# A change to a kernel

A Trainium2 kernel in Tile. Each change is traced through the code before it is run; then its result is given, and at the end why.

## The inputs

From the reference program:

~~~python
D_MODEL = 1024
BATCH = 1
SEQ = 256
DEPTH = 1
HEAD_DIM = 64
NSA_HEADS = D_MODEL // (2 * HEAD_DIM)
NSA_KV_GROUPS = max(1, NSA_HEADS // 4)
NSA_HPG = NSA_HEADS // NSA_KV_GROUPS
NSA_CMP_LEN = 32
NSA_CMP_STRIDE = 16
NSA_CMP_HID = 128
NSA_SEL_BLOCK = 64
NSA_SEL_TOP = 16
NSA_WINDOW = 512
NSA_Q_CHUNK = 64
MOBA_HEADS = D_MODEL // (2 * HEAD_DIM)
MOBA_BLOCK = 256
MOBA_TOP = 3
MOBA_Q_CHUNK = 32
N_EXPERTS = 32
TOP_K = 4
D_FF = 1024
SWIGLU_LIMIT = 7.0
SWIGLU_ALPHA = 1.702
MOE_BLOCK = 128
EPS = 1e-6
NEG = -1e30
FORCE_SCORE = 1e4
NSA_W = NSA_HEADS * HEAD_DIM
NSA_KV_W = NSA_KV_GROUPS * HEAD_DIM
MOBA_W = MOBA_HEADS * HEAD_DIM
MIX_W = NSA_W + MOBA_W
IN_WIDTHS = (NSA_W, NSA_KV_W, NSA_KV_W, NSA_KV_W, NSA_KV_W, NSA_KV_W, NSA_KV_W,
             3 * NSA_HEADS, MOBA_W, MOBA_W, MOBA_W)
IN_W = sum(IN_WIDTHS)
_gather_blocks = jax.vmap(jax.vmap(lambda blocks, idx: blocks[idx]))
DEPTH_2 = 2
N_META = 16
N_MIXERS = 2
SB_HEADS = 16
Q_BLOCK = 128
LRU_BLOCKS = 8
def setup_inputs(seed=0):
    out = dict(first_inputs(seed))
    for name, value in second_inputs(seed + 1).items():
        if name != "x":
            out[name + "_2"] = value
    return out
def setup_inputs(seed=0):
    import zlib
    import numpy as np
    out = dict(_drawn_inputs(seed))
    spreads = {}
    factors = {'ada_b': 2.932,
     'ln1_g': 8.0,
     'ln2_g': 4.435,
     'nsa_q_gain': 8.0,
     'nsa_k_gain': 8.0,
     'nsa_cmp_pos': 3.545,
     'moba_q_gain': 8.0,
     'moba_k_gain': 8.0,
     'router_b': 3.46,
     'exp_b1': 8.0,
     'exp_b2': 42.502,
     'norm_mix_2': 3.074,
     'lru_conv_b_2': 49.584,
     'lru_b_rg_2': 200.0,
     'lru_b_ig_2': 163.539,
     'norm_final_2': 23.533,
     'norm_mlp_2': 6.531}
    for name, (base, spread) in spreads.items():
        noise = np.random.default_rng([zlib.crc32(name.encode()), seed]).standard_normal(out[name].shape)
        drawn = base * np.exp(spread * noise) if base else spread * noise
        out[name] = jnp.asarray(drawn.astype(out[name].dtype))
    for name, factor in factors.items():
        out[name] = (out[name] * factor).astype(out[name].dtype)
    return out
~~~

## The kernel

This version passes the check below. Parts that the changes do not touch are left out, as marked.

~~~python
from contextlib import ExitStack
import numpy as np
import concourse.bass as bass
from concourse import mybir
F32 = mybir.dt.float32
F32R = mybir.dt.float32r
BF16 = mybir.dt.bfloat16
I32 = mybir.dt.int32
U32 = mybir.dt.uint32
AF = mybir.ActivationFunctionType
ALU = mybir.AluOpType
AX = mybir.AxisListType
ET = mybir.EngineType
PSUM = bass.MemoryType.PSUM
NEG = -1.0e30
EPS = 1e-6
S = 256
META = 16
NT = META + S
N_EXP = 32
N_WIDE = 2
N_FIRST = 2
LNEXP = "natural_log_exp_and_others"
def _consts():
    k = np.arange(128)
    a = np.arange(32)
    keep, once = {}, {}
    keep["ident"] = np.eye(128)
    keep["mean"] = np.full((128, 128), 1.0 / 1024)
    sel = np.zeros((128, 48))
# ... lines 31 to 69 left out
    once["keyrow"] = np.tile(ko, (128, 1))
# ... lines 71 to 73 left out
    once["caprow"] = np.tile(np.where(a < N_EXP - N_WIDE, 64.0, 128.0), (128, 1))
# ... lines 75 to 101 left out
    return off, np.ascontiguousarray(np.concatenate(cols, axis=1)), np.ascontiguousarray(x0)
class Stream:
    def __init__(self, nc, raw, spl, depth, ahead, cut):
        self.nc, self.raw, self.spl = nc, raw, spl
        self.items, self.units, self.raws = [], [], []
        self.left, self.tiles, self.done = [], {}, {}
        self.base = self.n_load = self.n_split = self.n_get = self.n_raw = 0
        self.ahead, self.cut = ahead, cut
        self.limit = self.hold = None
        self.bufs = [(lambda: raw.tile([128, 2048], F32, name="wraw", tag="wraw"), None, -1)] * depth
    def widen(self, places, until):
        self.bufs = [(p, until, -1) for p in places] + self.bufs
# ... lines 114 to 138 left out
    def split_to(self, n):
        nc = self.nc
        while self.n_split < min(n, len(self.units) if self.hold is None else self.hold):
            u = self.n_split
            i, view = self.units[u]
            if i >= self.n_load:
                break
            src = view(self.tiles[i])
            w = self.spl.tile([128, 2, 1024], F32R, name="wsp", tag="wsp")
            hi, lo = w[:, 0], w[:, 1]
            sh = src.shape
            hv, lv, lr = hi, lo, hi.bitcast(F32)
            if len(sh) == 3:
                hv, lv, lr = (x.rearrange("p (a b) -> p a b", a=sh[1]) for x in (hv, lv, lr))
            elif len(sh) == 4:
                hv, lv, lr = (x.rearrange("p (a b c) -> p a b c", a=sh[1], b=sh[2]) for x in (hv, lv, lr))
            nc.scalar.copy(out=hv, in_=src)
            e = nc.gpsimd if self.cut[u % len(self.cut)] == "P" else nc.vector
            e.tensor_tensor(out=lv, in0=src, in1=lr, op=ALU.subtract)
            self.done[u] = (hi, lo)
            self.n_split += 1
            self.left[i] -= 1
            if self.left[i] == 0:
                del self.tiles[i]
                self.pump()
# ... lines 164 to 168 left out
    def get_raw(self):
        i = self.raws[self.n_raw]
        self.n_raw += 1
        def used():
            self.left[i] = 0
            del self.tiles[i]
            self.pump()
        return self.tiles[i], used
# ... lines 177 to 190 left out
class Ker:
    def __init__(self, ctx, tc, A, coff, tap=None):
        self.ctx, self.tc, self.nc, self.A = ctx, tc, tc.nc, A
# ... lines 194 to 196 left out
    def pool(self, name, bufs=1, space=None, ctx=None):
# ... lines 198 to 211 left out
    def later(self, f, now=False):
        self.soon.append(f)
        if now:
            self.flush()
    def flush(self, keep=0):
        while len(self.soon) > keep:
            self.soon.pop(0)()
# ... lines 219 to 221 left out
    def mm3(self, o, wh, wl, xh, xl, first, last):
        mm = self.nc.tensor.matmul
        mm(o, lhsT=wh, rhs=xh, start=first, stop=False)
        mm(o, lhsT=wh, rhs=xl, start=False, stop=False)
        mm(o, lhsT=wl, rhs=xh, start=False, stop=last)
    def rsqrt(self, out, ms, tmp, tmp2, e=None):
        nc = self.nc
        p = out.shape[0]
        v = e or nc.vector
        nc.scalar.activation(out=out, in_=ms, func=AF.Ln, bias=self.eps[:p])
        nc.vector.tensor_scalar(out=tmp2, in0=ms, scalar1=EPS, scalar2=None, op0=ALU.add)
        nc.scalar.activation(out=out, in_=out, func=AF.Exp, scale=-0.5)
        v.tensor_tensor(out=tmp, in0=out, in1=out, op=ALU.mult)
        v.tensor_tensor(out=tmp, in0=tmp, in1=tmp2, op=ALU.mult)
        v.tensor_scalar(out=tmp, in0=tmp, scalar1=-0.5, scalar2=1.5, op0=ALU.mult, op1=ALU.add)
        v.tensor_tensor(out=out, in0=out, in1=tmp, op=ALU.mult)
    def square_in(self, k, src, n):
        nc = self.nc
        if k == 0:
            self.ss = self.ps_m.tile([128, 512], F32, name="ss", tag="ss", bufs=1)
        sq = self.tmp.tile([128, NT], F32, name="sq", tag="sq")
        nc.scalar.activation(out=sq[:, :n], in_=src, func=AF.Square)
        ss = self.ss
        self.later(lambda: nc.tensor.matmul(ss[:, :n], lhsT=self.c("mean"), rhs=sq[:, :n], start=(k == 0), stop=(k == 7)),
                   k == 7)
    def ar(self, tag, shape, dt, name):
        return self.arena.tile(shape, dt, name=name, tag="ar_" + tag)
    def widen(self, tags, until):
        self.st.widen([lambda t=t: self.ar(t, [128, 2048], F32, "wraw_" + t) for t in tags], until)
    def widen_split(self, until):
        st = self.st
        st.widen([lambda: st.spl.tile([128, 2048], F32, name="wraw_s", tag="wsp") for _ in range(5)], until)
    def setup(self):
        nc, A = self.nc, self.A
# ... lines 256 to 262 left out
        def c(name):
            o, n = self.koff[name]
            return self.cst[:, o:o + n]
# ... lines 266 to 268 left out
        self.mod = self.vec[:, o:o + 48]
# ... lines 270 to 275 left out
    def queue_pre(self):
        A, st = self.A, self.st
        ada = A["ada_w"][0]
        def add_ada(s, q):
            st.add([(_v("p (k n) -> p k n", k=2),
                     ada[q * 256:q * 256 + 256, s * 1024:s * 1024 + 1024].rearrange("(k p) n -> p k n", p=128))], ["raw"])
        rest = [(s, q) for s in (2, 4, 3, 5) for q in range(4)]
        def more(n=1):
# ... lines 284 to 293 stand in the diff
            st.add([(lambda t, g=g: t.rearrange("p (k g r) -> p k g r", k=8, g=2)[:, :, g], src[:, :, g, c * 128:c * 128 + 128])
                    for g in range(2)],
                   [lambda t, m=m: t.rearrange("p (k g r) -> p k g r", k=8, g=2)[:, :, :, m * 64:m * 64 + 64]
                    for m in range(2)])
# ... lines 298 to 317 left out
            st.add([(lambda t, b=b: t.rearrange("p (k n) -> p k n", k=4)[64 * b:64 * b + 64],
                     wo[256 * b:256 * b + 256, cs].rearrange("(k p) n -> p k n", p=64)) for b in range(2)],
                   [lambda t, m=m: t.rearrange("p (k n) -> p k n", k=4)[:, :, m * 256:m * 256 + 256] for m in range(2)])
            more()
# ... lines 322 to 365 stand in the diff
            if not self.side or (self.side[0][0] and st.raws[st.n_raw] not in st.tiles):
                break
            self.side.pop(0)[1]()
    def dense_t(self, m, xh, xl, n, evac, naux=1):
        wh, wl = (x.rearrange("p (k m) -> p k m", k=8) for x in self.st.get())
        ps = self.ps_d.tile([128, 512], F32, name="dps", tag="dps")
# ... lines 372 to 380 left out
    def dense_v(self, xh, xl, evac):
        mm = self.nc.tensor.matmul
        ps = [self.ps_d.tile([128, 512], F32, name="dps", tag="dps") for _ in range(2)]
# ... lines 384 to 397 left out
    def pre(self):
        nc, A, tc = self.nc, self.A, self.tc
        h = self.h
        X = slice(META, NT)
        ident = self.c("ident")
        with ExitStack() as ctx:
            pp = self.pp = self.pool("pre", ctx=ctx)
            self.ps_m = self.pool("ps_m", 1, PSUM, ctx=ctx)
            pa = self.pa = self.pool("ps_a", 1, PSUM, ctx=ctx)
            self.ps_d = self.pool("ps_d", 2, PSUM, ctx=ctx)
            oncet = self.ar("s5", [128, 2048], F32, "once")
            once = oncet[:, 0:A["once"].shape[1]]
            vvt = self.vvt = self.ar("b1", [128, 2048], F32, "vvt")
            self.k0, self.k1 = vvt[:, 1536:2048], oncet[:, 1536:2048]
# ... lines 412 to 418 left out
            def oc(name):
                o, n = self.ooff[name]
                return once[:, o:o + n]
            self.oc = oc
            cond = self.cond = pp.tile([128, 8], F32, name="cond")
# ... lines 424 to 426 left out
            nc.scalar.activation(out=cond, in_=cv, func=AF.Exp, scale=-1.0)
            nc.vector.tensor_scalar(out=cond, in0=cond, scalar1=1.0, scalar2=None, op0=ALU.add)
            nc.vector.reciprocal(out=cond, in_=cond)
            nc.vector.tensor_tensor(out=cond, in0=cond, in1=cv, op=ALU.mult)
            self.spread = self.ar("sg", [32, 16, 64], F32, "spread")
            nc.gpsimd.tensor_copy(out=self.spread, in_=ident[0:32, 0:16].unsqueeze(2).to_broadcast([32, 16, 64]))
            self.identb = self.cp.tile([128, 128], BF16, name="identb")
# ... lines 434 to 487 stand in the diff
            for k in range(8):
                sh = self.mod[:, k:k + 1]
                nc.scalar.activation(out=hh[:, k], in_=xT[:, k], func=AF.Identity, bias=sh)
# ... lines 491 to 499 stand in the diff
            self.route()
    def side_to(self, left):
        while len(self.side) > left:
            self.side.pop(0)[1]()
    def mixer(self, H, L):
# ... lines 505 to 508 left out
        nc, pp, oc, pa = self.nc, self.pp, self.oc, self.pa
        h = self.h
        X = slice(META, NT)
        ident = self.c("ident")
        nop = lambda: None
        zs = [self.ar("r0", [128, 8, S], F32, "z")]
        alibi = self.ar("s6", [128, 8, 384], BF16, "alibi")
        gh = pp.tile([128, 8, 24], F32R, name="gh")
        gl = pp.tile([128, 8, 24], F32R, name="gl")
        self.split(gh, gl, wg)
        w2dd = pp.tile([128, 2, 64], F32, name="w2dd")
        nc.gpsimd.tensor_copy(out=w2dd, in_=w2k[:, 0].unsqueeze(1).to_broadcast([128, 2, 64]))
        gain8 = pp.tile([128, 2], F32, name="gain8")
        for j, nm in enumerate(("nsa_q_gain", "moba_q_gain")):
# ... lines 523 to 533 left out
        def hid_part(i, q):
            def go():
                if q == 0:
                    state["hid"] = *self.st.get_raw(), self.ps_m.tile([128, 512], F32, name="hid", tag="m")
                w1, used, ps = state["hid"]
                w1 = w1.rearrange("p (l h) -> p l h", l=16)
                for l in range(4 * q, 4 * q + 4):
                    nc.tensor.matmul(ps[:, 0:31], lhsT=w1[:, l], rhs=kc[i][:, l], start=(l == 0), stop=(l == 15))
                if q == 3:
                    used()
                    hidden(i, ps)
            return go
        def hidden(i, ps):
            x = pp.tile([128, 2, 16], F32, name=f"hx{i}")
            t = pp.tile([128, 32], F32, name=f"ht{i}")
            e = pp.tile([128, 32], F32, name=f"he{i}")
# ... lines 550 to 563 left out
            hid.append(xf)
        kcbd = pp.tile([128, 32], F32, name="kcbd")
        kr = pp.tile([128, 4, 32], F32, name="kr")
        hd = pp.tile([128, 4, 32], F32, name="hd")
        def ckeys():
            ps = self.ps_m.tile([128, 512], F32, name="kcp", tag="m")
# ... lines 570 to 590 left out
        def ev_norm(group, i, n):
            def evac(m, ps):
# ... lines 593 to 597 left out
                sel = oc("hsel")[:, 30 - 2 * i:62 - 2 * i]
# ... lines 599 to 607 left out
        def scaled(group, i, gain):
            def go():
                t = zs[group][:, i]
                ps = self.ps_m.tile([128, 512], F32, name="hb", tag="m")
                nc.tensor.matmul(ps[:, 0:S], lhsT=self.spread[:, 2 * i:2 * i + 2].rearrange("p a b -> p (a b)"),
                                 rhs=state[group, "r"][:, 0], start=True, stop=True)
                nc.vector.scalar_tensor_tensor(out=t, in0=t, scalar=gain, in1=ps[:, 0:S], op0=ALU.mult, op1=ALU.mult)
# ... lines 615 to 680 left out
        def attend(n, t, q, k, v, heads, g, first, last):
            p, pt = aps[:, n % 2], pts[:, n % 2]
            st = {}
            def scores():
# ... lines 685 to 701 left out
                rs = m[:, 2, 0:4].rearrange("p (c a) -> p c a", c=2)
                for a in range(2):
                    for c, (o, n) in enumerate(((0, 128), (128, 256))):
                        nc.scalar.activation(out=p[:, a, o:o + n], in_=sp[:, a, o:o + n], func=AF.Exp,
                                             bias=ng[:, c, a:a + 1], accum_out=rs[:, c, a:a + 1])
            def soft():
                m = st["m"]
                rs = m[:, 2, 0:4].rearrange("p (c a) -> p c a", c=2)
                nc.vector.reciprocal(out=m[:, 2, 0:4], in_=m[:, 2, 0:4])
                if g is not None:
                    nc.vector.tensor_tensor(out=rs, in0=rs, in1=g, op=ALU.mult)
                for a in range(2):
                    for c, (o, n) in enumerate(((0, 128), (128, 256))):
                        nc.vector.tensor_scalar(out=p[:, a, o:o + n], in0=p[:, a, o:o + n], scalar1=rs[:, c, a:a + 1],
                                                scalar2=None, op0=ALU.mult)
            def turn():
                for a in range(2):
                    tp = (self.ps_m if a else pa).tile([128, 512], F32, name="tp", tag="m" if a else "tp")
                    for b in range(3):
                        nc.tensor.transpose(tp[:, b * 128:b * 128 + 128], p[:, a, b * 128:b * 128 + 128], ident)
                    if a:
                        nc.vector.tensor_copy(out=pt[:, a], in_=tp[:, 0:384])
                    else:
                        nc.scalar.copy(out=pt[:, a], in_=tp[:, 0:384])
            def values():
                if first:
                    ots[t] = self.ps_m.tile([128, 512], F32, name="ot", tag="ot", bufs=1)
                ot = ots[t]
                if first == "c":
                    nc.tensor.matmul(ot[:, 0:S], lhsT=vcz[:, t].rearrange("p g d -> p (g d)"), rhs=ptc, start=True, stop=False)
                for b, (o, n, q0) in enumerate(((0, 256, 0), (256, 128, 128))):
                    for a in range(2):
                        nc.tensor.matmul(ot[64 * a:64 * a + 64, q0:S], lhsT=v(a, b), rhs=pt[:, a, o:o + n],
                                         start=(first is True and b == 0), stop=(last and b == 1))
                if last:
                    self.split(self.oh[:, t], self.ol[:, t], ot[:, 0:S])
# ... lines 738 to 740 left out
        for t in range(4):
            hd2 = (t, t + 4)
            ats.append(attend(2 * t, t, qn[:, t], ksel, lambda a, b: vsw[:, b, 64 * a:64 * a + 64], hd2, gate(1, t), "c", False))
            ats.append(attend(2 * t + 1, t, qn[:, t], kwin, lambda a, b: vsw[:, b, 128 + 64 * a:192 + 64 * a], hd2, gate(2, t),
                              None, True))
        for t in range(4):
            ats.append(attend(8 + t, 4 + t, qm[:, t], kmo[:, t],
# ... lines 748 to 750 left out
        for i in range(n + 2):
            if i == 8:
                n_nsa = len(steps)
            if i >= 2:
                steps.append(ats[i - 2][2])
            if i < n:
                steps.append(ats[i][0])
# ... lines 758 to 762 left out
            steps.append(end)
        self.bg = [cvals, cscores, nop, csoft, nop, cturn] + steps[:n_nsa]
        self.st.cut = "P"
# ... lines 766 to 773 left out
            self.bg += rest[:1] + norms[:1]
            rest, norms = rest[1:], norms[1:]
        self.bg += steps[n_nsa + 1:]
        for i in range(2):
# ... lines 778 to 785 stand in the diff
                wh, wl = (x.rearrange("p (k m) -> p k m", k=4) for x in self.st.get())
                for j in range(2):
                    m = 2 * u + j
                    ms = slice(j * 128, j * 128 + 128)
                    ps = self.ps_d.tile([128, 512], F32, name="dps", tag="dps")
# ... lines 791 to 796 left out
                            self.fill()
                    self.aux()
                    nc.vector.scalar_tensor_tensor(out=h[:, m, X], in0=ps[:, :S], scalar=g1[:, m:m + 1], in1=h[:, m, X],
                                                   op0=ALU.mult, op1=ALU.add)
# ... lines 801 to 807 stand in the diff
        self.b1 = self.ar("b1", [64, 2048], F32R, "b1")
        self.route_early()
        self.widen(("r0", "r1", "r2", "r3"), self.post_first)
        self.st.cut = "DP"
        w_out_half(4, self.route_tile)
    def route_early(self):
        nc, A, pp, oc = self.nc, self.A, self.pp, self.oc
        ident = self.c("ident")
        a2 = self.a2 = self.cp.tile([128, 8], F32, name="a2")
        nc.vector.scalar_tensor_tensor(out=a2, in0=self.mod[:, 32:40], scalar=1.0, in1=self.V8("ln2_g"),
# ... lines 818 to 820 left out
        self.rwa = pp.tile([128, 8, 32], F32, name="rwa")
        nc.vector.tensor_tensor(out=self.rwa, in0=rw, in1=a2.unsqueeze(2).to_broadcast([128, 8, 32]), op=ALU.mult)
    def tables(self):
        nc, pp, oc = self.nc, self.pp, self.oc
# ... lines 825 to 828 left out
        self.before, self.onesb = cast("before", BF16, pp), cast("ones", BF16, pp)
# ... lines 830 to 834 left out
    def route_bias(self):
        nc, pp, oc = self.nc, self.pp, self.oc
# ... lines 837 to 839 left out
        nc.vector.tensor_tensor(out=t, in0=rw, in1=self.mod[:, 24:32].unsqueeze(2).to_broadcast([128, 8, 32]), op=ALU.mult)
        u = self.xn[:, 0, 256:288]
        nc.vector.tensor_reduce(out=u, in_=t.rearrange("p k e -> p e k"), axis=AX.X, op=ALU.add)
        nc.vector.scalar_tensor_tensor(out=u[0:32], in0=self.c("ident")[0:32, 0:32], scalar=self.V("rb")[0:32], in1=u[0:32],
                                       op0=ALU.mult, op1=ALU.add)
        self.lgb = pp.tile([128, 32], F32, name="lgbs")
        def spread():
            ps = self.ps_m.tile([128, 512], F32, name="lgb", tag="m")
# ... lines 848 to 850 left out
    def route_tile(self, m):
        nc = self.nc
        x = self.h[:, m, META:NT]
        if m == 0:
            self.ms = self.pp.tile([128, 2, 4], F32, name="ms")
            self.xn = self.ar("s2", [128, 2, 1024], F32, "xn")
            self.lt = self.ps_m.tile([128, 512], F32, name="lt", tag="ss", bufs=1)
            nat = self.pa.tile([128, 2, 512], F32, name="nat", tag="sc")
            self.nat = [[nat[:, 0], nat[:, 1]],
                        [self.pa.tile([128, 512], F32, name="nat", tag="tp"),
                         self.ps_m.tile([128, 512], F32, name="nat", tag="ot", bufs=1)]]
        def products():
# ... lines 863 to 866 left out
            for c in range(2):
                nc.tensor.transpose(self.nat[c][m // 4][:, m % 4 * 128:m % 4 * 128 + 128], x[:, c * 128:c * 128 + 128],
                                    self.c("ident"))
            if m in (3, 6, 7):
                o, n = {3: (0, 512), 6: (0, 384), 7: (384, 128)}[m]
                for c in range(2):
                    nc.scalar.activation(out=self.xn[:, c, 512:512 + n], in_=self.nat[c][m // 4][:, o:o + n], func=AF.Square, scale=2.0 ** -5,
                                         accum_out=self.ms[:, c, m // 3:m // 3 + 1] if m < 7 else self.ms[:, c, 0:1])
        self.later(products, m == 7)
        if m == 4:
            nc.scalar.copy(out=self.b1, in_=self.b1a)
            nc.gpsimd.tensor_tensor(out=self.b1[32:64], in0=self.b1a[32:64], in1=self.b1[32:64].bitcast(F32), op=ALU.subtract)
            self.widen(("s6",), self.known - 8)
        self.aux()
# ... lines 881 to 887 stand in the diff
        h = self.h
        X = slice(META, NT)
        ident = self.c("ident")
        self.widen(("s0",), self.known)
# ... lines 892 to 896 left out
        ms = pp.tile([128, 2], F32, name="mst")
        nc.vector.tensor_reduce(out=ms, in_=self.ms[:, :, 0:3], axis=AX.X, op=ALU.add)
        self.rsqrt(rn[:, 0], ms, rn[:, 1], rn[:, 2])
        lg = pp.tile([128, 2, 32], F32, name="lg")
        for c in range(2):
            nc.vector.scalar_tensor_tensor(out=lg[:, c], in0=self.lt[:, 32 * c:32 * c + 32], scalar=rn[:, 0, c:c + 1],
                                           in1=self.lgb, op0=ALU.mult, op1=ALU.add)
        self.tap("lg", lg)
        self.h2h = self.ar("s3", [128, 2, 1024], F32R, "h2h")
        self.h2l = self.ar("s4", [128, 2, 1024], F32R, "h2l")
        xn = self.xn
        def rows(q, c, e):
            o = slice(q * 512, q * 512 + 512)
            r, hi, lo, x = rn[:, 0, c:c + 1], self.h2h[:, c, o], self.h2l[:, c, o], self.nat[c][q]
            if e is nc.scalar:
                e.activation(out=hi, in_=x, func=AF.Copy, scale=r)
            elif e is nc.vector:
                e.scalar_tensor_tensor(out=lo, in0=x, scalar=r, in1=hi.bitcast(F32), op0=ALU.mult, op1=ALU.subtract)
            else:
                nc.scalar.activation(out=xn[:, c, o], in_=x, func=AF.Copy, scale=r)
# ... lines 917 to 920 left out
        mx = pp.tile([128, 2, 8], F32, name="mx")
        ix = pp.tile([128, 2, 8], U32, name="ix")
        ixf = pp.tile([128, 2, 4], F32, name="ixf")
# ... lines 924 to 926 left out
        sel = pp.tile([128, 2, 32], BF16, name="sel")
# ... lines 928 to 936 left out
        nc.vector.tensor_tensor(out=eq, in0=iota[:, 0:32].unsqueeze(1).to_broadcast([128, 8, 32]),
                                in1=ixf.rearrange("p c j -> p (c j)").unsqueeze(2).to_broadcast([128, 8, 32]), op=ALU.is_equal)
        with nc.allow_low_precision("zeros and ones"):
            nc.vector.tensor_reduce(out=sel, in_=eq.rearrange("p (c j) e -> p c e j", c=2), axis=AX.X, op=ALU.add)
# ... lines 941 to 943 left out
        rk = self.ps_m.tile([128, 512], F32, name="rk", tag="ss", bufs=1)
        mm(rk[0:32, 96:97], lhsT=sel[:, 0], rhs=self.onesb[:, 0:1], start=True, stop=False)
        mm(rk[0:32, 96:97], lhsT=sel[:, 1], rhs=self.onesb[:, 0:1], start=False, stop=True)
        mm(rk[:, 64:96], lhsT=self.onesb, rhs=sel[:, 0], start=True, stop=False)
        mm(rk[:, 64:96], lhsT=self.onesb, rhs=sel[:, 1], start=False, stop=True)
        mm(rk[:, 0:32], lhsT=self.before, rhs=sel[:, 0], start=True, stop=True)
        mm(rk[:, 32:64], lhsT=self.onesb, rhs=sel[:, 0], start=True, stop=False)
        mm(rk[:, 32:64], lhsT=self.before, rhs=sel[:, 1], start=False, stop=True)
        kr = pp.tile([32, 32], F32, name="keyr")
        kc = pp.tile([32, 4], F32, name="keyc")
# ... lines 954 to 957 left out
        slot = pp.tile([128, 2, 32], F32, name="slot")
        nc.vector.scalar_tensor_tensor(out=slot, in0=rk[:, 0:64].rearrange("p (c e) -> p c e", c=2), scalar=1.0, in1=sel,
# ... lines 960 to 962 left out
        nc.vector.tensor_reduce(out=kc[:, 1:2], in_=kr, axis=AX.X, op=ALU.add)
# ... lines 964 to 966 left out
        ids = self.ps_d.tile([128, 512], F32, name="ids", tag="dps")
# ... lines 968 to 970 left out
        tp = self.ps_m.tile([128, 512], F32, name="slt", tag="m")
        for c in range(2):
            nc.tensor.transpose(tp[0:32, c * 128:c * 128 + 128], slot[:, c], ident)
        sT = self.sT = self.k1[0:32]
        nc.vector.tensor_copy(out=sT[:, 0:256], in_=tp[0:32, 0:256])
        ps = self.ps_d.tile([128, 512], F32, name="slp", tag="dps")
        for c in range(2):
            mm(ps[:, c * 32:c * 32 + 32], lhsT=sT[:, c * 128:c * 128 + 128], rhs=P, start=True, stop=True)
        self.slotp = mp.tile([128, 2, 32], F32, name="slotp")
        nc.vector.tensor_copy(out=self.slotp, in_=ps[:, 0:64].rearrange("p (c e) -> p c e", c=2))
        self.P2 = mp.tile([64, 32], F32R, name="P2")
        self.e2 = mp.tile([64, 32], F32R, name="e2")
        for j in range(2):
            js = slice(32 * j, 32 * j + 32)
            nc.gpsimd.tensor_copy(out=self.P2[js], in_=P)
            nc.gpsimd.tensor_copy(out=self.e2[js], in_=ident[js, js])
        self.side_to(0)
        self.st.limit = None
    def gates(self, pool):
        nc = self.nc
        r = pool.tile([128, 2], F32, name="gr")
        nc.vector.reciprocal(out=r, in_=self.sm[:, 2:4])
        g = pool.tile([128, 2, 4], F32, name="gn")
        nc.vector.tensor_tensor(out=g, in0=self.g4, in1=r.unsqueeze(2).to_broadcast([128, 2, 4]), op=ALU.mult)
        eg = pool.tile([128, 8, 32], F32, name="geq")
        nc.vector.tensor_tensor(out=eg, in0=self.eq, in1=g.rearrange("p c j -> p (c j)").unsqueeze(2).to_broadcast([128, 8, 32]),
                                op=ALU.mult)
        G = pool.tile([128, 2, 32], F32, name="G")
        nc.vector.tensor_reduce(out=G, in_=eg.rearrange("p (c j) e -> p c e j", c=2), axis=AX.X, op=ALU.add)
        self.tap("G", G)
        return G
    def gates_t(self, G, ps):
        for c in range(2):
            self.nc.tensor.transpose(ps[0:32, c * 128:c * 128 + 128], G[:, c], self.c("ident"))
        return ps[0:32, 0:256]
    def gate_steps(self):
# ... lines 1007 to 1009 left out
        sg0 = self.ar("sg", [32, 512], F32, "sg0")
        gates = []
        def by_token():
            gates.append(self.gates(self.ep))
# ... lines 1014 to 1023 left out
        def bias2(m):
            def go():
                pb = self.pm.tile([128, 512], F32, name="pb", tag="m")
                nc.tensor.matmul(pb[:, 0:S], lhsT=self.b2[:, m * 128:m * 128 + 128], rhs=self.GT, start=True, stop=True)
                nc.vector.scalar_tensor_tensor(out=self.h[:, m, META:NT], in0=pb[:, 0:S], scalar=self.mod[:, 40 + m:41 + m],
                                               in1=self.h[:, m, META:NT], op0=ALU.mult, op1=ALU.add)
            return go
        def beyond():
# ... lines 1032 to 1034 left out
            nc.vector.tensor_reduce(out=kc[:, 0:1], in_=kr, axis=AX.X, op=ALU.add)
            ov = self.ov = mp.tile([32, S], F32, name="ov")
            nc.vector.tensor_scalar(out=ov, in0=self.sT[:, 0:256], scalar1=kc[:, 0:1], scalar2=None, op0=ALU.is_ge)
            nc.vector.tensor_reduce(out=kc[:, 1:2], in_=ov, axis=AX.X, op=ALU.add)
# ... lines 1039 to 1046 left out
    def overflow(self):
        nc, A, tc = self.nc, self.A, self.tc
        h = self.h
        X = slice(META, NT)
        n = nc.values_load(self.nov[0:1, 0:1], min_val=0, max_val=1024, skip_runtime_bounds_check_because="a count of tokens")
        with tc.If(n > 0):
            ep, pm = self.ep, self.pm
            h2 = self.ar("s2", [128, 8, S], F32, "h2")
            xr = self.ar("s1", [128, 2, 1024], F32, "ovr")
            nc.vector.tensor_tensor(out=xr, in0=self.h2h.bitcast(F32), in1=self.h2l.bitcast(F32), op=ALU.add)
            for k in range(8):
                rb = pm.tile([128, 512], F32, name="ovt", tag="m")
                for c in range(2):
                    nc.tensor.transpose(rb[:, c * 128:c * 128 + 128], xr[:, c, k * 128:k * 128 + 128], self.c("ident"))
                nc.scalar.activation(out=h2[:, k], in_=rb[:, 0:S], func=AF.Identity, bias=self.mod[:, 24 + k:25 + k],
                                     scale=self.a2[:, k:k + 1])
# ... lines 1063 to 1106 left out
        A, st = self.A, self.st
        st.hold = len(st.units)
# ... lines 1109 to 1138 left out
    def moe(self):
        nc, tc = self.nc, self.tc
        with ExitStack() as ctx:
# ... lines 1142 to 1152 left out
            for i in range(n + 1):
                if i < n:
# ... lines 1155 to 1163 left out
                    first, second = self.act_steps(self.jobs[i], ctxs[i])
# ... lines 1165 to 1181 left out
    def gather(self, gi):
# ... lines 1183 to 1187 left out
        sel = self.ep.tile([128, 2, 256], F32R, name="S", tag="S")
# ... lines 1189 to 1196 left out
        def tile(k):
            def go():
                g = self.pm.tile([128, 512], F32, name="gp", tag="m")[:, 0:tot]
                ks = slice(k * 128, k * 128 + 128)
                for i, x in enumerate((self.h2h, self.h2l)):
                    for c in range(2):
                        nc.tensor.matmul(g, lhsT=x[:, c, ks], rhs=sel[:, c, 0:tot], start=(i == c == 0), stop=(i == c == 1))
                nc.vector.tensor_scalar(out=xs[:, k, 0:tot], in0=g, scalar1=self.a2[:, k:k + 1],
                                        scalar2=self.mod[:, 24 + k:25 + k], op0=ALU.mult, op1=ALU.add)
            return go
# ... lines 1207 to 1235 left out
    def act_steps(self, job, c):
# ... lines 1237 to 1245 left out
        def fold(*ns):
            def go():
                os = [(g, l)[n // 2][R, (n % 2) * 512:(n % 2) * 512 + 512] for n in ns]
                for n, o in zip(ns, os):
                    nc.scalar.copy(out=o, in_=u[n][64:128])
                for n, o in zip(ns, os):
                    nc.vector.tensor_tensor(out=o, in0=u[n][R], in1=o, op=ALU.add)
# ... lines 1253 to 1265 left out
            st = c["st"] = ep.tile([128, S], F32R, name="st", tag="st", bufs=2)
# ... lines 1267 to 1273 left out
        def turn(q):
            def go():
                if q == 0:
                    c["at"] = self.ar("b1" if job is self.jobs[-1] else "s6", [128, 8, 128], F32, "at")
                n = 8 if C == 64 else 4
                t = self.pm.tile([128, 512], F32, name="at_ps", tag="m")
                for k in range(n):
                    kk = q * n + k
                    nc.tensor.transpose(t[:, k * C:k * C + C], l[R, kk * 128:kk * 128 + 128], self.c("ident")[R, R])
                tv = t.rearrange("p (k s) -> p k s", k=n)
                nc.scalar.copy(out=c["at"][:, q * n:q * n + n, 0:C], in_=tv)
# ... lines 1285 to 1294 left out
    def mm2(self, job, c):
# ... lines 1296 to 1304 left out
        at = c["at"]
        mm = nc.tensor.matmul
        for q in range(4):
            w, used = self.st.get_raw()
# ... lines 1309 to 1324 left out
        st = c["st"]
        h = self.h
        def combine(q):
            def go():
                if job is self.jobs[-1] and q == 2:
                    ps = self.pu.tile([128, 2, 512], F32, name="cb", tag="y")[:, 0]
                else:
                    ps = self.pm.tile([128, 512], F32, name="cb", tag="m")
                for m2 in range(2):
                    m = 2 * q + m2
                    o = ps[:, m2 * 256:m2 * 256 + 256]
                    mm(o, lhsT=yh[:, m * 128:m * 128 + 128], rhs=st, start=True, stop=False)
                    mm(o, lhsT=yl[:, m * 128:m * 128 + 128], rhs=st, start=False, stop=True)
                for m2 in range(2):
                    m = 2 * q + m2
                    o = ps[:, m2 * 256:m2 * 256 + 256]
                    nc.vector.scalar_tensor_tensor(out=h[:, m, META:NT], in0=o, scalar=self.mod[:, 40 + m:41 + m],
                                                   in1=h[:, m, META:NT], op0=ALU.mult, op1=ALU.add)
# ... lines 1343 to 1345 left out
        A, st = self.A, self.st
# ... lines 1347 to 1368 left out
    def post(self):
        nc = self.nc
        A = self.A
# ... lines 1372 to 1378 left out
    def norm_in(self, name, j, n, by_token=False):
# ... lines 1380 to 1382 left out
        self.ss = self.ps_m.tile([128, 512], F32, name="ss", tag="ss", bufs=1)
        ss, sums = self.ss, []
        pend = []
        def norm(k, src, part=None):
# ... lines 1387 to 1404 left out
            if part == 1:
# ... lines 1406 to 1410 left out
                acc = sums[0]
# ... lines 1412 to 1416 left out
            else:
                acc = self.pc.tile([128, NT], F32, name="sq", tag="nsum", bufs=2)[:, :n]
# ... lines 1419 to 1425 left out
            def total():
                if not by_token:
                    nc.tensor.matmul(ss[:, :n], lhsT=mean, rhs=acc, start=True, stop=True)
                    return
                for c in range(2):
                    nc.tensor.matmul(ss[:, c:c + 1], lhsT=acc[:, c * 128:c * 128 + 128], rhs=mean[:, 0:1], start=True,
                                     stop=True)
# ... lines 1433 to 1435 left out
    def factors(self, n, power):
        nc = self.nc
        rs = self.pc.tile([128, NT], F32, name="rs")[:, :n]
# ... lines 1439 to 1441 left out
    def dense(self, tiles, n, evac, start=None, x=None, at=(0, 5), hold=False):
        hi, lo = x or (self.hi, self.lo)
        held = None
        if x:
            tiles = list(tiles)
            two = [([w.rearrange("p (k m) -> p k m", k=8) for w in self.st.get()],
                    self.ps_d.tile([128, 512], F32, name="dps", tag="dps")) for _ in range(2)]
# ... lines 1449 to 1457 left out
            ps = self.ps_d.tile([128, 512], F32, name="dps", tag="dps")
# ... lines 1459 to 1476 left out
            ps = [self.ps_d.tile([128, 512], F32, name="dps", tag="dps") for _ in range(2)]
# ... lines 1478 to 1492 left out
                ps = self.ps_d.tile([128, 512], F32, name="dps", tag="dps")
# ... lines 1494 to 1501 left out
    def sb_steps(self, t):
# ... lines 1503 to 1505 left out
        st = {}
        mm = nc.tensor.matmul
        parts = {"b": ([128, 2, 128], 128), "a": ([128, 2, 256], 128), "m": ([128, NT], 32)}
# ... lines 1509 to 1517 left out
            nc.tensor.transpose(tr[:, 0:128], vT[:, META:META + 128], self.c("ident"))
            nc.tensor.transpose(tr[:, 128:256], vT[:, META + 128:NT], self.c("ident"))
# ... lines 1520 to 1523 left out
        def bank(x):
            shape, p = parts[x]
            z = self.ps_o.tile(shape, F32, name="z" + x, tag="z" + x, bufs=1)
            z = st["z" + x] = z[:p]
            st["f" + x] = z if x == "m" else z.rearrange("p a b -> p (a b)")
            return z
# ... lines 1530 to 1602 left out
        def values():
            v, wa, wb, wm = st["v"], st["wa"], st["wb"], st["wm"]
            ot = self.ps_m.tile([128, 512], F32, name="ot", tag="ss", bufs=1)[:, 0:NT]
# ... lines 1606 to 1658 left out
                    nc.vector.scalar_tensor_tensor(out=qT, in0=ps, scalar=0.125, in1=f["rs"], op0=ALU.mult, op1=ALU.mult)
# ... lines 1660 to 1666 left out
                    nc.vector.tensor_tensor(out=x, in0=ps, in1=f["rs"], op=ALU.mult)
# ... lines 1668 to 1755 left out
                nc.vector.tensor_tensor(out=r[:, 3:3 + NT], in0=ps, in1=f["rs"], op=ALU.mult)
# ... lines 1757 to 1790 left out
                nc.vector.tensor_tensor(out=gt[:, m], in0=ps[:, META:NT], in1=f["rs"][:, META:NT], op=ALU.mult)
# ... lines 1792 to 1818 left out
        self.mlp(h, 1, META, S, last=True)
# ... lines 1820 to 1829 left out
        ps = [ps_f.tile([128, 512], F32, name=f"f{i}", bufs=1) for i in range(4)]
# ... lines 1831 to 1872 left out
def build(ctx, tc, A, coff, tap=None, stages=("pre", "moe", "post")):
# ... lines 1874 to 1877 left out
        K.st = Stream(nc, K.pool("raw", 4), K.pool("spl", 5), 4, 4, "PPD")
# ... lines 1879 to 1891 left out
def kernel(**inputs):
# ... lines 1893 to 1897 left out
    (koff, keep), (ooff, once) = _consts()
# ... lines 1899 to 1901 left out
    arrays, A = {}, {}
    for name, a in list(inputs.items()) + [("keep", keep), ("once", once), ("vecs", vecs), ("x0", x0)]:
        a = np.ascontiguousarray(a)
        arrays[f"in_{name}"] = a
        A[name] = nc.dram_tensor(f"in_{name}", a.shape, mybir.dt.from_np(a.dtype), kind="ExternalInput").ap()
    A["out"] = nc.dram_tensor("out_0", (1, S, 1024), F32, kind="ExternalOutput").ap()
# ... lines 1908 to 1912 left out
~~~

## The check

Each version is built for the chip and then run in the instruction-level simulator with its race detector on. The run must end, and the outputs must be finite and agree with the reference within bounds. A version can fail by a data race, a semaphore race, a deadlock, NaN or inf, wrong values, a read of memory that it has not written, or a refusal by the build. The simulator fills memory that was never written with NaN and refuses most reads of bytes that still belong to an earlier tile. Tile gives a tile its slot at its first write; tiles of one tag take their slots in the order in which the code first writes them, while other ready work may be reordered; a deadlock over slots is found when the kernel is built.

## Change 1, to the kernel above

~~~diff
--- before.py
+++ after.py
@@ -284,10 +284,11 @@
             for _ in range(n):
                 add_ada(*rest.pop(0))
         w = A["w_in"][0]
-        for s in (1, 0):
-            for q in range(4):
-                add_ada(s, q)
+        for q in range(4):
+            add_ada(1, q)
         add_cols(st, w, 512, 256)
+        for q in range(4):
+            add_ada(0, q)
         cw = A["nsa_cmp_w1"][0]
         for c in range(2):
             src = w[:, 0:512].rearrange("(k p) (g r) -> p k g r", p=128, g=2)
@@ -322,44 +323,38 @@
         for c in range(2):
             add_half(st, wo[:, c * 512:c * 512 + 512], 512, 512)
         more(len(rest))
-    def ada(self, s, acc, pool, tag, first=0):
+    def ada(self, s, pool, tag, whole=False):
         nc = self.nc
-        accs = [acc]
-        def part(k):
+        st, parts = {}, []
+        def part(q):
             def go():
-                if k % 2 == 0:
-                    self.ada_t = self.st.get_raw()
-                t, used = self.ada_t
-                w = t[:, (k % 2) * 1024:(k % 2) * 1024 + 1024]
-                if k in (1, 3, 5) and self.mid is not None:
-                    b, t = self.mid[:, 0], self.mid[:, 1]
-                    nc.scalar.activation(out=t if len(accs) > 1 else b, in_=w, func=AF.Copy, scale=self.cond[:, k:k + 1])
-                    if len(accs) > 1:
-                        nc.gpsimd.tensor_tensor(out=b, in0=b, in1=t, op=ALU.add)
-                    else:
-                        accs.append(b)
-                elif k == first:
-                    nc.vector.tensor_scalar(out=acc, in0=w, scalar1=self.cond[:, k:k + 1], scalar2=None, op0=ALU.mult)
-                else:
-                    nc.vector.scalar_tensor_tensor(out=acc, in0=w, scalar=self.cond[:, k:k + 1], in1=acc,
-                                                   op0=ALU.mult, op1=ALU.add)
-                if k % 2:
-                    used()
+                t, used = self.st.get_raw()
+                if q == 0 or not whole:
+                    st["ps"] = pool.tile([128, 512], F32, name="adap", tag=tag)
+                ps = st["ps"][:, 0:256]
+                for i in range(2):
+                    c = self.cond[:, 2 * q + i:2 * q + i + 1].to_broadcast([128, 32])
+                    for j in range(4):
+                        o = i * 1024 + j * 256
+                        nc.tensor.matmul(ps[32 * j:32 * j + 32], lhsT=c, rhs=t[:, o:o + 256],
+                                         start=(i == 0 and (q == 0 or not whole)), stop=(i == 1 and (q == 3 or not whole)))
+                used()
+                if whole and q < 3:
+                    return
+                x = self.acc[:, s % 2, q]
+                nc.vector.tensor_copy(out=x, in_=ps)
+                parts.append(x)
             return go
-        def total(i):
-            def go():
-                ps = pool.tile([128, 512], F32, name="adat", tag=tag)
-                if len(accs) > 1:
-                    nc.vector.tensor_tensor(out=acc, in0=acc, in1=accs.pop(), op=ALU.add)
-                for m in range(4):
-                    nc.tensor.transpose(ps[:, m * 128:m * 128 + 128], acc[:, i * 512 + m * 128:i * 512 + m * 128 + 128],
-                                        self.c("ident"))
-                t = self.pp.tile([128, 4], F32, name="adas", tag="adas", bufs=2)
-                nc.vector.tensor_reduce(out=t, in_=ps.rearrange("p (m n) -> p m n", m=4), axis=AX.X, op=ALU.add)
-                m4 = self.mod[:, 8 * s + 4 * i:8 * s + 4 * i + 4]
-                nc.vector.tensor_tensor(out=m4, in0=t, in1=m4, op=ALU.add)
-            return go
-        return [part(k) for k in range(8)] + [total(i) for i in range(2)]
+        def total():
+            ps = pool.tile([128, 512], F32, name="adat", tag=tag)
+            sel = self.c("ident").rearrange("p (j a) -> p j a", j=4)[:, :, 0]
+            for b in range(2):
+                for i, x in enumerate(parts):
+                    nc.tensor.matmul(ps[:, 4 * b:4 * b + 4], lhsT=x[:, b * 128:b * 128 + 128], rhs=sel, start=(i == 0),
+                                     stop=(i == len(parts) - 1))
+            m8 = self.mod[:, 8 * s:8 * s + 8].rearrange("p (j b) -> p b j", b=2)
+            nc.vector.tensor_tensor(out=m8, in0=ps[:, 0:8].rearrange("p (b j) -> p b j", b=2), in1=m8, op=ALU.add)
+        return [part(q) for q in range(4)] + [total]
     def aux(self, n=1):
         st = self.st
         for _ in range(n):
@@ -434,54 +429,25 @@
             nc.gpsimd.tensor_copy(out=self.identb, in_=ident)
             for k in range(8):
                 self.square_in(k, h[:, k, X], S)
-            self.mid = None
-            acc2 = self.ar("s4", [128, 2, 1024], F32, "acc")
-            acc = [acc2[:, i] for i in range(2)]
-            s1, s0 = self.ada(1, acc[0], self.ps_d, "dps"), self.ada(0, acc[1], self.ps_d, "dps", 2)
-            mid = [self.ar("s6", [128, 1024], F32, "mid"), vvt[:, 0:1024]]
-            def by_scalar(k):
-                def go():
-                    if k == 0:
-                        self.ada_t = self.st.get_raw()
-                    t, used = self.ada_t
-                    nc.scalar.activation(out=mid[k], in_=t[:, k * 1024:k * 1024 + 1024], func=AF.Copy, scale=self.cond[:, k:k + 1])
-                    if k:
-                        used()
-                        nc.gpsimd.tensor_tensor(out=mid[0], in0=mid[0], in1=mid[1], op=ALU.add)
-                return go
-            s0 = [by_scalar(0), by_scalar(1)] + s0[2:]
-            for f in s1[0:4]:
-                f()
+            self.acc = self.ar("s4", [128, 2, 4, 256], F32, "acc")
+            s1, s0 = self.ada(1, pa, "tp", True), self.ada(0, self.ps_m, "ot", True)
             rs = pp.tile([128, 3, S], F32, name="rs1", tag="hr")
-            self.rsqrt(rs[:, 0], self.ss[:, :S], rs[:, 1], rs[:, 2], nc.gpsimd)
+            self.rsqrt(rs[:, 0], self.ss[:, :S], rs[:, 1], rs[:, 2])
             xT = self.ar("s1", [128, 8, S], F32, "xs1")
             for k in range(8):
-                nc.gpsimd.tensor_tensor(out=xT[:, k], in0=h[:, k, X], in1=rs[:, 0], op=ALU.mult)
-            for f in s1[4:]:
+                nc.vector.tensor_tensor(out=xT[:, k], in0=h[:, k, X], in1=rs[:, 0], op=ALU.mult)
+            for f in s1:
                 f()
+            nc.sync.dma_start(out=once, in_=A["once"])
             a1 = pp.tile([128, 8], F32, name="a1")
             nc.vector.scalar_tensor_tensor(out=a1, in0=self.mod[:, 8:16], scalar=1.0, in1=self.V8("ln1_g"),
                                            op0=ALU.add, op1=ALU.mult)
-            for f in s0[0:2]:
-                f()
             for k in range(8):
                 nc.scalar.activation(out=xT[:, k], in_=xT[:, k], func=AF.Copy, scale=a1[:, k:k + 1])
-            for f in s0[2:4]:
-                f()
-            nc.vector.tensor_tensor(out=acc[1], in0=acc[1], in1=mid[0], op=ALU.add)
-            for f in s0[4:6]:
-                f()
-            nc.sync.dma_start(out=once, in_=A["once"])
-            self.st.split_to(1)
-            t, used = self.st.get_raw()
-            for i in range(2):
-                for k in (6, 7):
-                    a = acc[1][:, i * 512:i * 512 + 512]
-                    o = (k - 6) * 1024 + i * 512
-                    nc.vector.scalar_tensor_tensor(out=a, in0=t[:, o:o + 512], scalar=self.cond[:, k:k + 1], in1=a,
-                                                   op0=ALU.mult, op1=ALU.add)
-            used()
-            for f in s0[8:]:
+            self.st.cut = "D"
+            self.st.split_to(2)
+            self.st.cut = "PPD"
+            for f in s0:
                 f()
             hh = self.ar("s2", [128, 8, S], F32R, "hh")
             hl = self.ar("s3", [128, 8, S], F32R, "hl")
@@ -491,9 +457,8 @@
                 nc.vector.scalar_tensor_tensor(out=hl[:, k], in0=xT[:, k], scalar=sh, in1=hh[:, k].bitcast(F32),
                                                op0=ALU.add, op1=ALU.subtract)
             self.side = []
-            for s, a in ((2, 0), (4, 1), (3, 0), (5, 1)):
-                self.side += [(k in (0, 2, 4, 6), f) for k, f in enumerate(self.ada(s, acc[a], self.ps_m, "m"))]
-            self.side.insert(-2, (False, lambda: None))
+            for s in (2, 4, 3, 5):
+                self.side += [(k < 4, f) for k, f in enumerate(self.ada(s, self.ps_m, "m"))]
             self.mixer(lambda k: hh[:, k], lambda k: hl[:, k])
             self.tap("oh", self.oh)
             self.tap("x1T", h)
@@ -778,8 +743,7 @@
             self.dense_v(H, L, lambda c, ps, i=i: nc.scalar.copy(out=vm[:, c, i * 256:i * 256 + 256], in_=ps))
         while state.get("done", -1) < 3:
             self.fill()
-        self.mid = self.ar("s3", [128, 2, 1024], F32, "mid2")
-        self.side_to(28)
+        self.side_to(15)
         g1 = self.mod[:, 16:24]
         def w_out_half(t0, after):
             for u in range(4):
@@ -801,7 +765,7 @@
                     after(m)
         w_out_half(0, lambda m: None)
         self.fill(len(self.bg))
-        self.side_to(21)
+        self.side_to(10)
         self.b1a = self.ar("s6", [64, 2048], F32, "b1a")
         for j in range(2):
             nc.sync.dma_start(out=self.b1a[32 * j:32 * j + 32], in_=self.A["exp_b1"][0])
@@ -881,7 +845,7 @@
         if m > 3:
             self.st.cut = "P"
         if m == 5:
-            self.side_to(11)
+            self.side_to(5)
             self.route_bias()
     def route(self):
         nc, A, tc, pp, oc = self.nc, self.A, self.tc, self.pp, self.oc
~~~

### Trace

1. The diff, in order.
   - `queue_pre`: the item of columns 512:768 moves between the s=1 and s=0 raw items.
   - `ada`: VectorE sums become TensorE matmuls into a `[128, 512]` PSUM tile, copied to `self.acc[:, s % 2, q]`. `total` becomes two groups of matmuls and one add into `mod`.
   - `pre`: `acc` is now `[128, 2, 4, 256]` in `ar_s4`; the `s6` `mid` goes. s=1 uses `pa` tag `tp`, s=0 uses `ps_m` tag `ot`. `rsqrt` and the `xT` products move to VectorE, the `once` DMA moves up, and `split_to(2)` runs with cut "D".
   - Side list: 5 entries for each of 4 values of s, with no empty entry.
   - `mixer`, `route_tile`: `mid2` in `s3` goes; `side_to` takes 15, 10 and 5.

2. Which row meets which weight? A raw tile holds `"(k p) n -> p k n"` of rows `q*256 : q*256+256`, so columns `i*1024 + n` are row `256q + 128i + p`. The scale is `cond[:, 2q+i]`: q=0 gives 0,1; q=1 gives 2,3; q=3 gives 6,7. The removed code used `k` with tile `k // 2`, half `k % 2`, the same pairing.

3. Are the matmuls legal? `lhsT` is `[128, 1]` broadcast to `[128, 32]`: K=128, M=32, both operands F32. `rhs` is 256 columns. The output is 32 partitions at 0, 32, 64, 96 and 1 KiB of one bank. The Trainium skill, "TensorE: Matmul & The Clock Gate", allows those four output starts and takes the column tile from them. `o` runs 0, 256, 512, 768 and then 1024 to 1792, ending at 2048, the tile's width.

4. Do the four `start` flags harm each other in one bank? For `whole`, q=0, i=0 starts j=0..3, and everything through q=3, i=1 accumulates. The Trainium skill, "PSUM — Partial Sum Buffer", says `first_mm` clears one bank on the 32-partition quadrants written, and groups in different quadrants are independent. Each j is exactly one quadrant. For not `whole`, each q takes a new tile and starts at its i=0. All row tiles are the full 128 rows, so the ban on different row tiles sharing a bank is not met.

5. Is all of `ps` written before the copy? `ps` is columns 0:256; four quadrants of 32 rows fill all 128 partitions. `whole` writes only `acc[:, s%2, 3]` and `parts` has that one entry. Otherwise four entries are written. Nothing reads an unwritten part of `acc`.

6. Does `total` put the sums in the right columns? `sel` takes identity columns 0, 32, 64, 96, so output `[m, 4b+j]` is `x[32j, 128b+m]`, summed over parts. That is modulation column `256j + 128b + m`, hence `mod` column `8s + 2j + b`. `m8` splits 8 as `(j b)` with b=2 and reorders to `b j`; the PSUM view is `(b j)`. For j=3, b=1 both give column 7. Group b=0 ends before b=1 starts, and clearing bits leaves its data. The add has one PSUM input and one SBUF input, legal for VectorE.

7. Does `acc` get reused too soon? s = 2, 4, 3, 5 select halves 0, 0, 1, 1. The part for s=4 overwrites what the total for s=2 read, an ordinary write-after-read that Tile tracks. `s6` is now first used by `alibi`; `s3` goes from `hl` to `h2h`. No printed reader of `mid` remains.

8. Are raw tiles present when fetched? Items 0..3 are s=1. Each `used()` deletes and pumps; items 4 (columns) and 5..7 (s=0, q=0..2) are next in the queue. `split_to(2)` takes both units of item 4: 256 columns by 8 is 2048 floats, two units of 1024. `left` reaches 0 and the tile is deleted; item 8 is s=0, q=3. Then q=0..3 fetch items 5..8 in queue order. The body of `pump` is left out, but the order fits. Cut "D" sends the subtract to VectorE, and "PPD" is restored.

9. Do the `side_to` numbers match the needs? Total 20. `side_to(15)` completes s=2 before `g1 = mod[:, 16:24]`; 10 completes s=4 before `a2` reads `mod[:, 32:40]`; 5 completes s=3 before `route_bias` reads `mod[:, 24:32]`. Raws consumed by the last two points are at least 8 and 12, as with the old 21 and 11; at the first it is at least 4 against 6, fewer.

10. Can the tag `m` deadlock? Side parts now take an `m` tile each. Every part fills and empties its tile without needing a later `m` tile. `hid_part` holds one over q=0..3; a part falling between would wait for `hidden`, whose remaining matmuls need only `kc` and a raw tile already fetched, and other ready work may be moved ahead. How `hid_part` is queued against the side list, and so how the shared `get_raw` order interleaves, is left out; no printed line mixes them.

11. What if s=5 is unfinished when `route` writes `h2l` in `s4`? After `side_to(5)`, m=6 and 7 each call `aux` twice, so one entry or none may be left for `side_to(0)`. Tile's release of `acc` depends on all its accessors, so `h2l` waits for the last read. The remaining entry needs `m` after `slt`, and the chain `lt`, `lg`, `sel`, `rk`, `slot`, `slt` reads no `h2l`. By the data alone no cycle appears.

12. `tp` and `ot`: s=1's sum tile is copied out before `adat` takes `tp`; the same holds for `ot` with s=0. Both tags are one bank, already present, so PSUM does not grow. `rsqrt` on VectorE reads `ss` from PSUM in only one input. The `once` DMA still precedes the printed `oc` reads in `mixer`.

13. Forecast: no fault follows from the printed lines. The riskiest new access is the four accumulations sharing a bank, closed by the per-quadrant clearing and `32 * j:32 * j + 32`. The remaining doubt is the hidden queueing of the compression weights among the side entries. The version should pass.

Verdict before the run: it passes the check (chance of passing: 77 in 100).

### Result

The version deadlocked.

~~~text
DeadlockException: Deadlock detected!
Tile adap_470 (needed by I-471, InstMatmult from kernel.py::339) is waiting for a slot of tag 'm' of pool 'ps_m' (bufs=1); all of that tag's slots are held by hid_465.
Tile wraw_513 (needed by I-514, InstDMACopy from kernel.py::136) is waiting for a slot of tag 'wraw' (without tag= or offset=, a tile's tag is its name) of pool 'raw' (bufs=4); all of that tag's slots are held by wraw_240, wraw_431, wraw_433, wraw_511.
If the tiles on a line above must be live at the same time, raise bufs= for their tag or give some of them another tag.
  line 1872, in kernel: with _tile.TileContext(nc) as tc:
~~~

## Trying a fix

Tag `m` of `ps_m` has one slot. `hid_part` opens `hid` in it at q=0, and only the evacuation in `hidden`, called at q=3, ends its use. `hid_465` is followed by numbers 466 to 469, which fit q=0's four matmuls. Next comes `adap_470`, first written by I-471: a side part opened inside the group, ahead of q=1. The change sets this off with `st["ps"] = pool.tile(...)` in every side part; the removed parts used no PSUM. Step 10 dismissed the case by counting on reordering. The `wraw_513` line is likely the consequence: stalled readers free no raw slot. Side parts and an open `hid` need different tags. `ot` suits `hid`: both hidden results are needed before `values` opens attention's `ot`, whereas side parts in `ot` would collide with attention.

~~~diff
--- before.py
+++ after.py
@@ -500,5 +500,5 @@
             def go():
                 if q == 0:
-                    state["hid"] = *self.st.get_raw(), self.ps_m.tile([128, 512], F32, name="hid", tag="m")
+                    state["hid"] = *self.st.get_raw(), self.ps_m.tile([128, 512], F32, name="hid", tag="ot", bufs=1)
                 w1, used, ps = state["hid"]
                 w1 = w1.rearrange("p (l h) -> p l h", l=16)
~~~

With `hid` in `ot`, each side part can take `m`, copy out and free it while the hidden sum stays open. The s=0 tiles in `ot` end before the mixer, and attention's come after both hidden sums. The bank already exists, so PSUM does not grow. The risks are a left-out user of `ot` inside the mixer, and a left-out placement of `hid_part` that counts the old side entries and so pairs raw weights wrongly. Chance of passing: 73 in 100.

The patched version passed the check.

The pass confirms that moving `hid` to `ot` removes the deadlock; the patched version was not run on a chip. The patch cures the fault for the check and keeps the whole change. It gives up only the freedom of `hid` to overlap other `ot` tiles. That both hidden results precede attention's `ot`, and that `hidden` ends the tile's use, are assumptions that rest partly on left-out bodies. No other printed place needs the same repair.

## Why change 1 failed

What decides is the single slot of tag "m" in `ps_m`: Tile releases its holder only after the last access, and a tile shared by separately queued closures keeps it throughout. Before the change the parts summed into SBUF `acc`, and only the totals took "m". Why those missed an open `hid` is not printed. The message shows the side part waiting for `hid`; the lines that queue it inside the group, and what kept the remaining `hid` matmuls from going first, are not printed.

On a chip. The build stops while the instructions are being ordered, so no program exists and nothing reaches a chip.

The trace in hindsight. Step 10 saw the exact hazard, "a part falling between would wait for `hidden`", then closed it with "other ready work may be moved ahead" and "no printed line mixes them". The first assumed that the remaining matmuls would be ready and chosen ahead of the waiting one; nothing printed guarantees that. The second treated an unseen queue as harmless.

The printed code pointed the other way. `hid_part(i, q)` returns one closure per quarter, which serves little purpose unless other work runs between them. The change also made each of the four side parts per `s` take "m", where before only the two totals did.

Step 13 inherited the error: it named the quadrant accumulations as the riskiest access and kept the hidden queueing only as a remaining doubt. The patched version keeps those accumulations and passed.

Step 11 considered whether `h2l` could take `s4` while a side entry is left, and found no cycle by the data alone. The patched version leaves that code as it was, and its pass showed no deadlock there.

To carry over. When a change makes a step allocate from a one-buffer PSUM tag, list every tile of that tag that stays open across separately queued closures. Assume that the new tile can be written between two of them, and do not count on reordering to close the older one.
